# A change to a kernel

A Trainium2 kernel in Tile. Each change is traced through the code before it is run; then its result is given, and at the end why.

## The reference

~~~python
import math
import jax, jax.numpy as jnp
from jax import lax
import numpy as np
D_MODEL = 2048
BATCH = 1
SEQ = 512
DEPTH = 1
SGU_WIDTH = D_MODEL // 2
SGU_CHUNK = 128
SGU_GROUPS = 8
SGU_GROUP_DIM = SGU_WIDTH // SGU_GROUPS
HY_WIDTH = D_MODEL // 2
HY_ORDER = 2
HY_SHORT = 3
HY_EMB = 33
HY_BANDS = (HY_EMB - 1) // 2
HY_FILTER_HIDDEN = 64
HY_DIRS = 2
HY_DECAY_TARGET = 1e-2
HY_FAST_DECAY = 0.3
HY_SLOW_DECAY = 1.5
HY_FILTER_INIT_SCALE = 0.05
N_BRANCHES = 2
D_FF = 4 * D_MODEL
IN_WIDTH = 2 * SGU_WIDTH + (HY_ORDER + 1) * HY_WIDTH + N_BRANCHES * D_MODEL
N_MOD = 6
DEEPNORM_ALPHA = (2.0 * DEPTH) ** 0.25
DEEPNORM_BETA = (8.0 * DEPTH) ** -0.25
LN_EPS = 1e-5
kernel_name = "hybrid_gmlp_hyena_deepnorm_adaln_block"
def layer_norm(x, g, b):
    xf = x.astype(jnp.float32)
    mu = jnp.mean(xf, axis=-1, keepdims=True)
    var = jnp.mean(jnp.square(xf - mu), axis=-1, keepdims=True)
    y = (xf - mu) * lax.rsqrt(var + LN_EPS) * g.astype(jnp.float32) + b.astype(jnp.float32)
    return y.astype(x.dtype)
def spatial_gating(u, v, ln_g, ln_b, w_s, b_s):
    bsz, s, _ = v.shape
    n_chunks = s // SGU_CHUNK
    vn = layer_norm(v, ln_g, ln_b).reshape(bsz, n_chunks, SGU_CHUNK, SGU_GROUPS, SGU_GROUP_DIM)
    mixed = jnp.einsum('gqp,bnpgc->bnqgc', w_s, vn) + b_s.T[None, None, :, :, None]
    return u * mixed.reshape(bsz, s, SGU_WIDTH)
def short_conv(z, w, b):
    s = z.shape[1]
    pad = HY_SHORT // 2
    zp = jnp.pad(z, ((0, 0), (pad, HY_SHORT - 1 - pad), (0, 0)))
    return sum(w[j] * zp[:, j:j + s] for j in range(HY_SHORT)) + b
def hyena_filters(L, w1, b1, w2, b2, freq, w3):
    f32 = jnp.float32
    t = jnp.linspace(0.0, 1.0, L, dtype=f32)[:, None]
    omega = 2.0 * math.pi * jnp.arange(L, dtype=f32)[:, None] / L
    bands = jnp.linspace(1e-4, HY_BANDS - 1, HY_BANDS, dtype=f32)[None, :]
    feats = jnp.concatenate([t, jnp.cos(bands * omega), -jnp.sin(bands * omega)], axis=-1)
    fr = freq.astype(f32)
    h = jnp.sin(fr * (feats @ w1.astype(f32) + b1.astype(f32)))
    h = jnp.sin(fr * (h @ w2.astype(f32) + b2.astype(f32)))
    h = h @ w3.astype(f32)
    min_decay = math.log(HY_DECAY_TARGET) / HY_SLOW_DECAY
    max_decay = math.log(HY_DECAY_TARGET) / HY_FAST_DECAY
    deltas = jnp.abs(jnp.linspace(min_decay, max_decay, HY_WIDTH, dtype=f32))
    window = jnp.exp(-t * deltas)
    return h.reshape(L, HY_DIRS, HY_ORDER, HY_WIDTH) * window[:, None, None, :]
def two_sided_spectrum(h_fwd, h_bwd):
    L, ch = h_fwd.shape
    k = jnp.concatenate([h_fwd.at[0].add(h_bwd[0]), jnp.zeros((1, ch), h_fwd.dtype), h_bwd[:0:-1]], axis=0)
    return jnp.fft.rfft(k, axis=0)
def fft_long_conv(u, k_spec, skip):
    L = u.shape[1]
    uf = u.astype(jnp.float32)
    y = jnp.fft.irfft(jnp.fft.rfft(uf, n=2 * L, axis=1) * k_spec[None], n=2 * L, axis=1)[:, :L]
    return (y + uf * skip.astype(jnp.float32)).astype(u.dtype)
def hyena(z, conv_w, conv_b, w1, b1, w2, b2, freq, w3, skip):
    z = short_conv(z, conv_w, conv_b)
    v, x1, x2 = jnp.split(z, HY_ORDER + 1, axis=-1)
    filt = hyena_filters(z.shape[1], w1, b1, w2, b2, freq, w3)
    y = v
    for n, gate in enumerate((x1, x2)):
        k_spec = two_sided_spectrum(filt[:, 0, n], filt[:, 1, n])
        y = gate * fft_long_conv(y, k_spec, skip[n])
    return y
def setup_inputs(seed: int = 0) -> dict:
    key = jax.random.key(seed)
    keys = iter(jax.random.split(key, 40))
    D = D_MODEL
    L = DEPTH
    def nrm(shape, scale):
        return jax.random.normal(next(keys), shape, jnp.float32) * scale
    return {
        "x": nrm((BATCH, SEQ, D), 1.0),
        "c": nrm((BATCH, D), 1.0),
        "w_ada": nrm((L, D, N_MOD * D), 0.5 * D ** -0.5),
        "b_ada": nrm((L, N_MOD * D), 0.02),
        "w_in": nrm((L, D, IN_WIDTH), D ** -0.5),
        "b_in": nrm((L, IN_WIDTH), 0.02),
        "sgu_ln_g": 1.0 + nrm((L, SGU_WIDTH), 0.05),
        "sgu_ln_b": nrm((L, SGU_WIDTH), 0.02),
        "sgu_w": nrm((L, SGU_GROUPS, SGU_CHUNK, SGU_CHUNK), SGU_CHUNK ** -0.5),
        "sgu_b": 1.0 + nrm((L, SGU_GROUPS, SGU_CHUNK), 0.1),
        "hy_conv_w": nrm((L, HY_SHORT, (HY_ORDER + 1) * HY_WIDTH), HY_SHORT ** -0.5),
        "hy_conv_b": nrm((L, (HY_ORDER + 1) * HY_WIDTH), 0.02),
        "hy_w1": nrm((L, HY_EMB, HY_FILTER_HIDDEN), HY_EMB ** -0.5),
        "hy_b1": nrm((L, HY_FILTER_HIDDEN), 0.1),
        "hy_w2": nrm((L, HY_FILTER_HIDDEN, HY_FILTER_HIDDEN), HY_FILTER_HIDDEN ** -0.5),
        "hy_b2": nrm((L, HY_FILTER_HIDDEN), 0.1),
        "hy_freq": 1.0 + nrm((L, HY_FILTER_HIDDEN), 0.1),
        "hy_w3": nrm((L, HY_FILTER_HIDDEN, HY_DIRS * HY_ORDER * HY_WIDTH), HY_FILTER_INIT_SCALE * HY_FILTER_HIDDEN ** -0.5),
        "hy_skip": nrm((L, HY_ORDER, HY_WIDTH), 0.5),
        "w_branch_a": nrm((L, SGU_WIDTH, D), DEEPNORM_BETA * SGU_WIDTH ** -0.5),
        "w_branch_b": nrm((L, HY_WIDTH, D), DEEPNORM_BETA * HY_WIDTH ** -0.5),
        "w_o": nrm((L, D, D), DEEPNORM_BETA * D ** -0.5),
        "b_o": nrm((L, D), 0.02),
        "ln1_g": 1.0 + nrm((L, D), 0.05),
        "ln1_b": nrm((L, D), 0.02),
        "w_m1": nrm((L, D, D_FF), DEEPNORM_BETA * D ** -0.5),
        "b_m1": nrm((L, D_FF), 0.02),
        "w_m2": nrm((L, D_FF, D), DEEPNORM_BETA * D_FF ** -0.5),
        "b_m2": nrm((L, D), 0.02),
        "ln2_g": 1.0 + nrm((L, D), 0.05),
        "ln2_b": nrm((L, D), 0.02),
    }
def reference(x, c, w_ada, b_ada, w_in, b_in, sgu_ln_g, sgu_ln_b, sgu_w, sgu_b,
              hy_conv_w, hy_conv_b, hy_w1, hy_b1, hy_w2, hy_b2, hy_freq, hy_w3, hy_skip,
              w_branch_a, w_branch_b, w_o, b_o, ln1_g, ln1_b,
              w_m1, b_m1, w_m2, b_m2, ln2_g, ln2_b):
    split_pts = [SGU_WIDTH, 2 * SGU_WIDTH, 2 * SGU_WIDTH + (HY_ORDER + 1) * HY_WIDTH]
    cond = jax.nn.silu(c)
    for l in range(DEPTH):
        mod = (cond @ w_ada[l] + b_ada[l])[:, None, :]
        sh1, sc1, g1, sh2, sc2, g2 = jnp.split(mod, N_MOD, axis=-1)
        h = x * (1.0 + sc1) + sh1
        z = h @ w_in[l] + b_in[l]
        z_u, z_v, z_h, z_g = jnp.split(z, split_pts, axis=-1)
        y_a = spatial_gating(jax.nn.gelu(z_u, approximate=False), jax.nn.gelu(z_v, approximate=False),
                             sgu_ln_g[l], sgu_ln_b[l], sgu_w[l], sgu_b[l]) @ w_branch_a[l]
        y_b = hyena(z_h, hy_conv_w[l], hy_conv_b[l], hy_w1[l], hy_b1[l], hy_w2[l], hy_b2[l],
                    hy_freq[l], hy_w3[l], hy_skip[l]) @ w_branch_b[l]
        gate_a, gate_b = jnp.split(jax.nn.sigmoid(z_g), N_BRANCHES, axis=-1)
        mix = (gate_a * y_a + gate_b * y_b) @ w_o[l] + b_o[l]
        x = layer_norm(DEEPNORM_ALPHA * x + g1 * mix, ln1_g[l], ln1_b[l])
        h = x * (1.0 + sc2) + sh2
        f = jnp.square(jax.nn.relu(h @ w_m1[l] + b_m1[l])) @ w_m2[l] + b_m2[l]
        x = layer_norm(DEEPNORM_ALPHA * x + g2 * f, ln2_g[l], ln2_b[l])
    return x
_drawn_inputs = setup_inputs
def setup_inputs(seed=0):
    import zlib
    import numpy as np
    out = dict(_drawn_inputs(seed))
    spreads = {}
    factors = {'b_ada': 7.731,
     'b_in': 8.0,
     'sgu_ln_g': 64.0,
     'sgu_ln_b': 200.0,
     'sgu_b': 64.0,
     'hy_conv_w': 2.674,
     'hy_conv_b': 8.0,
     'hy_w1': 4.505,
     'hy_b1': 8.0,
     'hy_w2': 3.888,
     'hy_b2': 8.0,
     'hy_freq': 8.0,
     'hy_w3': 3.717,
     'hy_skip': 2.926,
     'b_o': 45.618,
     'ln1_b': 2.839,
     'b_m1': 8.0,
     'b_m2': 8.0,
     'ln2_b': 2.772}
    for name, (base, spread) in spreads.items():
        noise = np.random.default_rng([zlib.crc32(name.encode()), seed]).standard_normal(out[name].shape)
        drawn = base * np.exp(spread * noise) if base else spread * noise
        out[name] = __import__('jax').numpy.asarray(drawn.astype(out[name].dtype))
    for name, factor in factors.items():
        out[name] = (out[name] * factor).astype(out[name].dtype)
    return out
~~~

## The kernel

This version passes the check below. Parts that the changes do not touch are left out, as marked.

~~~python
import math
from contextlib import ExitStack
import numpy as np
import concourse.bass as bass
import concourse.tile as tile
from concourse import mybir
from concourse._compat import with_exitstack
from concourse.masks import make_identity
F32 = mybir.dt.float32
F32R = mybir.dt.float32r
AF = mybir.ActivationFunctionType
OP = mybir.AluOpType
PSUM = bass.MemoryType.PSUM
DRAM = bass.MemoryType.DRAM
P = 128
D = 2048
L = 512
KC = D // P
W = 1024
FF = 8192
SLAB = 8
NSLAB = FF // (SLAB * P)
HID = 64
EMB = 33
# ... lines 25 to 33 left out
def block_kernel(ctx: ExitStack, tc: tile.TileContext, t):
    nc = tc.nc
    const = ctx.enter_context(tc.tile_pool(name="const", bufs=1))
    heap = ctx.enter_context(tc.tile_pool(name="heap", bufs=39))
    actp = ctx.enter_context(tc.tile_pool(name="actp", bufs=KC))
    wts = ctx.enter_context(tc.tile_pool(name="wts", bufs=3))
    small = ctx.enter_context(tc.tile_pool(name="small", bufs=2))
    dram = ctx.enter_context(tc.tile_pool(name="dram", bufs=1, space=DRAM))
    psum = ctx.enter_context(tc.tile_pool(name="psum", bufs=8, space=PSUM))
    ALL = slice(0, L)
    HALVES = slice(0, L // 2), slice(L // 2, L)
    def slot(name, dt=F32):
        return heap.tile([P, 512], dt, name=name, tag="slot")
    def slot_pair(name):
        return slot(name + "h", F32R), slot(name + "l", F32R)
    def act_pair(kc):
        both = actp.tile([P, 1024], F32R, name=f"act{kc}", tag="act")
        return both[:, 0:512], both[:, 512:1024]
    def bank(name):
        return psum.tile([P, 512], F32, name=name, tag="bank")
    def f32(ap):
        return ap.bitcast(F32)
    def load(dst, src):
        nc.sync.dma_start(dst, src)
        return dst
# ... lines 59 to 90 stand in the diff
            if w is None:
                self.done = True
                return
            raw = wts.tile([P, 1024], F32, name="wraw", tag="wraw")
            load(raw, w[cg, kp])
            self.raw.append((raw, (w.name, cg, kp)))
        def take(self, w, cg, kp):
            while self.raw and len(self.ready) <= self.ahead:
                raw, what = self.raw.pop(0)
                hi = wts.tile([P, 1024], F32R, name="whi", tag="whi")
                lo = wts.tile([P, 1024], F32R, name="wlo", tag="wlo")
                split(raw, hi, lo)
                self.ready.append((hi, lo, what))
                self.load()
            hi, lo, what = self.ready.pop(0)
            assert what == (w.name, cg, kp), (what, w.name, cg, kp)
            return hi, lo
    weights = Weights()
    background = []
    def dense_steps(out, w, cg, pairs, act, tok=ALL, by_token=False, stages=None, tail=False):
        n = tok.stop - tok.start
        full = [bank(f"d{i}") for i in range(4)]
        out.extend(b[:, :n] for b in full)
        def products(i, kp, hi, lo):
            for j in range(2):
                kc = 2 * kp + j
                ah, al = act[kc]
                first, last = kc == 0, kc == 2 * pairs - 1
# ... lines 119 to 129 left out
        kept = []
        for kp in range(pairs):
# ... lines 132 to 151 left out
    def dense(*args, **kw):
        out = []
        for _ in dense_steps(out, *args, **kw):
            pass
        return out
# ... lines 157 to 166 left out
    def cload(name, shape):
        return load(const.tile(list(shape), F32, name="c_" + name), t[name])
    hw1 = cload("hw1", (EMB, HID))
    featT = load(slot("featT")[:EMB], t["featT"])
    hcol = cload("hcol", (HID, 3))
    hw2 = cload("hw2", (HID, HID))
    bada = cload("bada", (P, 6, KC))
    cond = const.tile([P, D], F32, name="cond")
    for h in range(4):
        c_ = slice(512 * h, 512 * (h + 1))
# ... lines 177 to 179 left out
    inv_d = const.tile([P, 1], F32, name="inv_d")
    nc.vector.memset(inv_d, 1.0 / D)
    mean4 = const.tile([P, P], F32, name="mean4")
    nc.vector.memset(mean4, 1.0 / 512.0)
    dots = const.tile([P, 6, KC, 2], F32, name="dots")
    mod = const.tile([P, 6, KC], F32, name="mod")
    class Modulation:
        def __init__(self, order, room=lambda: 0):
            self.order, self.raw, self.room = [(m, kc, h) for m, kc in order for h in range(2)], [], room
        def load(self):
            early = sum(r[0] for r in self.raw)
            more = early < min(self.room(), 8)
            if self.order and (more or len(self.raw) - early < 3):
                m, kc, h = self.order.pop(0)
                if more:
                    raw = actp.tile([P, 1024], F32, name="araw", tag="act")
                else:
                    raw = wts.tile([P, 1024], F32, name="araw", tag="araw")
                load(raw, t["ada"][m, kc, h])
                self.raw.append((more, raw, m, kc, h))
        def step(self):
            _, raw, m, kc, h = self.raw.pop(0)
            nc.vector.scalar_tensor_tensor(raw, raw, 1.0, cond[:, 1024 * h:1024 * (h + 1)], op0=OP.mult,
                                           op1=OP.mult, accum_out=dots[:, m, kc, h:h + 1])
            if len(self.raw) < 8:
                self.load()
# ... lines 206 to 212 stand in the diff
        def __init__(self, w, x, hid, out):
            self.out = out[:HID]
            ps = bank("flt")
            nc.tensor.matmul(ps[:HID], w, x, start=True, stop=True)
            nc.scalar.activation(self.out, ps[:HID], AF.Identity, bias=hfb[:, hid:hid + 1], scale=hcol[:, 2:3])
        def finish(self):
            s, k, x = self.out, slot("sine_k")[:HID], slot("sine_x")[:HID]
            nc.vector.tensor_scalar(k, s, 1.0 / TWO_PI, MAGIC, op0=OP.mult, op1=OP.add)
            for c in (C1, C2, C3):
                nc.vector.tensor_scalar(x, k, -MAGIC, -c, op0=OP.add, op1=OP.mult)
                nc.vector.tensor_tensor(s, s, x, op=OP.add)
            nc.vector.tensor_scalar(s, s, math.pi, -math.pi, op0=OP.min, op1=OP.max)
            nc.scalar.activation(s, s, AF.Sin)
            return s
    def table(name, tiles):
        out = [load(slot(name), t[name][i]) for i in range(tiles)]
        def columns(k):
            return out[k // 4][:, k % 4 * P:(k % 4 + 1) * P]
        return columns
    class Forward:
        def __init__(self, src, cs):
            self.src, self.cs = src, cs
        def minus(self, out, a, b):
            if self.cs:
                nc.vector.scalar_tensor_tensor(out, a, -1.0, b, op0=OP.mult, op1=OP.add)
            else:
                nc.vector.tensor_tensor(out, a, b, op=OP.subtract)
        def even(self):
            ee = bank("f_ee")
            nc.tensor.matmul(ee, fc(4 * self.cs), self.src[0], start=True, stop=True)
            self.e0, self.ea = slot("bf_e0"), slot("bf_ea")
            nc.scalar.copy(self.e0, ee)
            self.eo = bank("f_eo")
            nc.tensor.matmul(self.eo, fc(4 * self.cs + 1), self.src[2], start=True, stop=True)
        def odd(self):
            self.o = []
            for cols in ((2, 3), (6, 8)) if self.cs == 0 else ((6, 7), (2, 9)):
                o = bank("f_o")
                for i, k in enumerate(cols):
                    nc.tensor.matmul(o, fc(k), self.src[2 * i + 1], start=(i == 0), stop=(i == 1))
                self.o.append(o)
        def sums(self, tiles):
            nc.vector.tensor_tensor(self.ea, self.e0, self.eo, op=OP.add)
            self.minus(self.e0, self.e0, self.eo)
            for half, e in enumerate((self.ea, self.e0)):
                o = self.o[half]
                nc.vector.tensor_tensor(tiles[half], e, o, op=OP.add)
                self.minus(tiles[2 + half], e, o)
# ... lines 261 to 292 stand in the diff
                ps = bank("flt")
# ... lines 294 to 315 stand in the diff
        hi, lo = act_pair(kc)
        sc, sh = mod[:, 1, kc:kc + 1], mod[:, 0, kc:kc + 1]
        nc.scalar.activation(hi, xt, AF.Identity, bias=sh, scale=sc)
# ... lines 319 to 383 stand in the diff
            n = 8 * which + 4 * hf + i
            z, y = slot("hz"), slot("hy")
            nc.scalar.activation(z, ps[i], AF.Identity, bias=bin_c[:, 16 + n:17 + n], scale=1.0)
            nc.scalar.activation(y, ps[i], AF.Identity, bias=cb[:, n:n + 1], scale=hcw[:, n, 1:2])
            nc.vector.scalar_tensor_tensor(y[:, 1:], z[:, :L - 1], hcw[:, n, 0:1], y[:, 1:],
                                           op0=OP.mult, op1=OP.add)
            nc.vector.scalar_tensor_tensor(y[:, :L - 1], z[:, 1:], hcw[:, n, 2:3], y[:, :L - 1],
# ... lines 391 to 396 stand in the diff
            nc.tensor.transpose(ps[:, i * P:(i + 1) * P], src[i].rearrange("c (p k) -> c k p", k=4)[:, cl, :], ident)
        x = slot("tok")
        nc.scalar.copy(x, ps)
        dst.append(x)
    class Conv:
        def __init__(self, o, hf):
            self.o, self.hf, self.u, self.c, self.s, self.k = o, hf, [], [], [], []
        def odd(self):
            self.fw = [Forward(self.u, cs) for cs in range(2)]
            got = []
            for cs in range(2):
                one, three, x, y = bank("f_1"), bank("f_3"), slot("odd"), slot("odd")
                nc.tensor.matmul(three, fc(4 * cs + 3), self.u[3], start=True, stop=True)
                nc.scalar.copy(x, three)
                nc.tensor.matmul(one, fc(4 * cs + 2), self.u[1], start=True, stop=True)
                nc.vector.tensor_tensor(y, one, x, op=OP.add)
                nc.vector.tensor_tensor(x, one, x, op=OP.subtract)
                got.append((y, x))
            (ca, sb), (sa, cb) = got
            self.fw[0].o, self.fw[1].o = (ca, cb), (sa, sb)
        def even(self, cs):
            fw, out = self.fw[cs], (self.c, self.s)[cs]
            fw.even()
# ... lines 420 to 427 stand in the diff
            ck, sk = self.k[i]
            c_, s_, x = self.c[i], self.s[i], slot("prod")
            nc.vector.tensor_tensor(x, s_, sk, op=OP.mult)
            nc.vector.tensor_tensor(sk, c_, sk, op=OP.mult)
            nc.vector.tensor_tensor(c_, c_, ck, op=OP.mult)
            nc.vector.tensor_tensor(s_, s_, ck, op=OP.mult)
            nc.vector.tensor_tensor(c_, c_, x, op=OP.subtract)
            nc.vector.tensor_tensor(s_, s_, sk, op=OP.add)
        def fold(self, part):
            def both(a, b):
                s = slot("sum")
                nc.vector.tensor_tensor(s, a, b, op=OP.add)
                nc.vector.tensor_tensor(a, a, b, op=OP.subtract)
                return s, a
            if part < 2:
                x = (self.c, self.s)[part]
                a, am = both(x[0], x[2])
                b, bm = both(x[1], x[3])
            if part == 0:
                self.ce, self.co = both(a, b)
                self.ca, self.cb = am, bm
            elif part == 1:
                self.so, self.se = both(am, bm)
                self.sa, self.sb = a, b
            else:
                x1, x3 = both(self.ca, self.sb)
                y1, y3 = both(self.sa, self.cb)
                self.y = (self.ce, self.se), (x1, y1), (self.co, self.so), (x3, y3)
    COLUMN = 0, 2, 1, 3
    def inverse(y, cl, gate, dst):
        ps = bank("inv")
        for cs in range(2):
            nc.tensor.matmul(ps, ic(4 * cs + COLUMN[cl]), y[cl][cs], start=(cs == 0), stop=(cs == 1))
# ... lines 461 to 472 stand in the diff
        bh, bl = slot_pair("B")
        split(gate, bh, bl)
        Bp.append((bh, bl))
    def do(f, *args):
        return lambda: f(*args)
    c1, c2 = [Conv(0, hf) for hf in range(2)], [Conv(1, hf) for hf in range(2)]
    xg = [], []
    def into(conv, src):
        return {1: [do(to_tokens, src, cl, conv.u) for cl in range(2)],
                2: [do(to_tokens, src, cl, conv.u) for cl in range(2, 4)],
                3: [do(conv.odd)], 4: [do(conv.even, 0), do(conv.fetch, 0)], 5: [do(conv.even, 1), do(conv.fetch, 1)],
                6: [do(conv.times, 0), do(conv.fetch, 2)], 7: [do(conv.times, 1), do(conv.fetch, 3)]}
    def between(conv):
        return {0: [do(conv.times, 2)], 1: [do(conv.times, 3)], 2: [do(conv.fold, 0)], 3: [do(conv.fold, 1)],
                4: [do(conv.fold, 2)]}
    def out_of(conv, gate, dst, after):
        return {1: [do(to_tokens, gate, cl, dst) for cl in range(2)],
                2: [do(to_tokens, gate, cl, dst) for cl in range(2, 4)],
                3: [lambda: [inverse(conv.y, cl, dst[cl], got) for cl in (0, 2)]],
                4: [lambda: [inverse(conv.y, cl, dst[cl], got) for cl in (1, 3)], lambda: after.u.extend(dst)],
                6: [do(after.odd)], 7: [do(after.even, 0)]}
    def merged(*parts):
        out = {}
        for p_ in parts:
            for k, v in p_.items():
# ... lines 498 to 523 stand in the diff
        for i in range(4):
            n = 40 + 16 * branch + 4 * cg + i
            s_ = slot("sg")
# ... lines 527 to 535 stand in the diff
            mix.append(sg[i])
    zv = [[None, None] for _ in range(4)]
    mv = const.tile([P, 4, 2], F32, name="mv")
    st = const.tile([P, 4, 2, 6], F32, name="st")
    for hf in range(2):
        bb = load(slot("bvb"), t["b_v"][hf:hf + 1].broadcast_to([P, 512]))
        ps = dense(t["w_in"], 2 + hf, 8, h1, by_token=True)
        for i in range(4):
            zv[i][hf] = slot(f"zv{i}{hf}")
            nc.vector.tensor_tensor(zv[i][hf], ps[i], bb, op=OP.add)
        for i in range(4):
            nc.scalar.activation(zv[i][hf], zv[i][hf], AF.Gelu)
        for i in range(4):
            nc.vector.bn_stats(st[:, i, hf], zv[i][hf])
    def normed():
        for i in range(4):
            nc.vector.bn_aggr(mv[:, i], st[:, i])
        return rstd_of(mv[:, :, 1])
    def norm_rows(hf):
        return [load(slot("sln"), t[n][hf:hf + 1].broadcast_to([P, 512])) for n in ("sgu_g", "sgu_lb")]
    def norm(hf, i):
        (lg, lb), z = ln_rows[hf], zv[i][hf]
        nc.vector.tensor_scalar(z, z, mv[:, i, 0:1], rv[:, i:i + 1], op0=OP.subtract, op1=OP.mult)
        nc.vector.tensor_tensor(z, z, lg, op=OP.mult)
        nc.vector.tensor_tensor(z, z, lb, op=OP.add)
    def rows(hf):
# ... lines 562 to 565 left out
        ps = bank("mix")
# ... lines 567 to 573 left out
    mixed = [], []
# ... lines 575 to 577 left out
    stages = {1 + i: [do(norm, 0, i)] for i in range(4)}
    stages.update({5: [do(norm, 1, 0)], 6: [do(norm, 1, 1), do(rows, 0)], 7: [do(norm, 1, 2), do(norm, 1, 3)]})
    sg = gate(0, 0, stages)
    for hf in range(2):
        stages = {k: [do(spatial, k // 3, i, mixed[k // 3]) for i in (2 * (k % 3) - 2, 2 * (k % 3) - 1)]
# ... lines 583 to 585 left out
        ps = dense(t["w_in"], hf, 8, h1, stages=stages)
# ... lines 587 to 598 left out
    for cg in range(4):
        if cg:
            sg = gate(0, cg)
        ps = dense(t["w_a"], cg, 4, Ap,
                   stages={k: [do(parts, 3 * k + j) for j in range(3)] for k in range(4)} if cg == 3 else None)
# ... lines 604 to 610 left out
    for kc in range(12, KC):
        parts(kc)
    class Norm:
# ... lines 614 to 616 left out
        def first(self, chunks):
# ... lines 618 to 626 left out
        def add(self, chunks, fresh=False, tok=ALL):
# ... lines 628 to 638 left out
        def sums(self, tok):
            ps = bank("ln_ps")
            for k, acc in enumerate((self.s, self.s2)):
                for i in range(2):
                    c0 = tok.start + i * P
                    nc.tensor.matmul(ps[:, 2 * k + i:2 * k + i + 1], acc[:, c0:c0 + P], inv_d, start=True, stop=True)
            m = small.tile([P, 4], F32, name="ln_m", tag="ln_m")
            nc.vector.tensor_copy(m, ps[:, 0:4])
            v = small.tile([P, 2], F32, name="ln_v", tag="ln_v")
            nc.vector.tensor_mul(v, m[:, 0:2], m[:, 0:2])
            nc.vector.tensor_tensor(v, m[:, 2:4], v, op=OP.subtract)
            nc.vector.tensor_scalar(v, v, 0.0, None, op0=OP.max)
            r = rstd_of(v)
            nc.vector.scalar_tensor_tensor(m[:, 0:2], m[:, 0:2], -1.0, r, op0=OP.mult, op1=OP.mult)
            self.cols = r, m
# ... lines 654 to 672 left out
    gbo, a2, s2, ag, ab = (lnc[:, i] for i in range(5))
# ... lines 674 to 687 left out
    def add_to(ln, ps, gate_, cg, count, tok=ALL):
# ... lines 689 to 717 left out
    for cg in range(4):
        stages = {2: [do(residual, 4 * cg + i) for i in range(4)]}
# ... lines 720 to 735 left out
    def hidden(ps, n0, f, tok=ALL):
# ... lines 737 to 757 left out
    w1, w2 = t["w_m1"], t["w_m2"]
    n1 = SLAB // 4
    for s in range(NSLAB):
        f = []
        for cg in range(n1):
# ... lines 763 to 768 left out
            else:
                stages = {k: [do(skip_path, 2 * k + j) for j in range(2)] for k in range(8)} if n0 == 4 else None
# ... lines 771 to 776 left out
        for cg in range(3):
            stages = {}
            if cg == 1:
                stages = {2: [do(first_group, ln2)], 3: [(lambda n=n: ln2.shifted(r1[n])) for n in range(4, 8)]}
            if cg == 2:
                stages = {k: [(lambda n=n: ln2.shifted(r1[n])) for n in range(8 + 2 * k, 10 + 2 * k)] for k in range(4)}
            add_to(ln2, dense(w2, 4 * s + cg, SLAB // 2, f, stages=stages), g2, cg, cg > 0)
        add_to(ln2, dense(w2, 4 * s + 3, SLAB // 2, f, HALVES[0], tail=True), g2, 3, True, HALVES[0])
        ps = dense(w2, 4 * s + 3, SLAB // 2, f, HALVES[1], tail=True,
                   stages={1: [do(ln2.sums, HALVES[0])], "tail": [do(ln2.spread, HALVES[0])] + [
# ... lines 787 to 798 left out
def _transforms():
# ... lines 800 to 803 left out
    fwd = np.zeros((3, 128, 512), np.float32)
# ... lines 805 to 809 left out
    return fwd, inv
def _features():
# ... lines 812 to 815 left out
    arg = (bands * omega).astype(f)
    feats = np.concatenate([tt, np.cos(arg), -np.sin(arg)], axis=-1).astype(f)
    lo, hi = math.log(1e-2) / 1.5, math.log(1e-2) / 0.3
    deltas = np.abs(np.linspace(lo, hi, W)).astype(f)[None, :]
    win = np.exp((-tt * deltas).astype(f)).astype(f)
    return np.ascontiguousarray(feats.T), win
def _blocks(w, pairs_last=True):
    k, n = w.shape
    a = w.reshape(k // 256, 2, 128, n // 512, 512).transpose(3, 0, 2, 1, 4)
    return np.ascontiguousarray(a).reshape(n // 512, k // 256, 128, 1024)
def _layout(x, c, w_ada, b_ada, w_in, b_in, sgu_ln_g, sgu_ln_b, sgu_w, sgu_b,
            hy_conv_w, hy_conv_b, hy_w1, hy_b1, hy_w2, hy_b2, hy_freq, hy_w3, hy_skip,
            w_branch_a, w_branch_b, w_o, b_o, ln1_g, ln1_b,
            w_m1, b_m1, w_m2, b_m2, ln2_g, ln2_b):
    con = np.ascontiguousarray
    col = lambda v: con(v.reshape(-1, 128).T)
    feats, win = _features()
    fwd, inv = _transforms()
# ... lines 834 to 840 stand in the diff
    a["skip"] = con(hy_skip[0].reshape(2, 2, 512))
    a["xT"] = con(x[0].T).reshape(KC, 128, L)
    a["ada"] = con(w_ada[0].T.reshape(6, KC, 128, 2, 1024).transpose(0, 1, 3, 2, 4))
    a["bada"] = con(b_ada[0].reshape(6, KC, 128).transpose(2, 0, 1))
    a["w_in"] = _blocks(w_in[0])
    a["bin"] = col(b_in[0])
    a["b_v"] = con(b_in[0][W:2 * W]).reshape(2, 512)
    cw = np.concatenate([hy_conv_w[0], hy_conv_b[0][None]], axis=0)
    a["hcw"] = con(cw.reshape(4, 24, 128).transpose(2, 1, 0))
    a["sgu_g"], a["sgu_lb"] = con(sgu_ln_g[0]).reshape(2, 512), con(sgu_ln_b[0]).reshape(2, 512)
    a["sgu_w"] = con(sgu_w[0].reshape(2, 4, 128, 128).transpose(0, 3, 1, 2)).reshape(2, 128, 512)
    a["sgu_b"] = con(sgu_b[0]).reshape(2, 512)
    a["w_a"], a["w_b"], a["w_o"] = _blocks(w_branch_a[0]), _blocks(w_branch_b[0]), _blocks(w_o[0])
    vecs = np.stack([b_o[0], ln1_g[0], ln1_b[0], b_m2[0], ln2_g[0], ln2_b[0]])
    a["cols"] = con(vecs.reshape(6, KC, 128).transpose(2, 0, 1))
    a["w_m1"], a["bm1"] = _blocks(w_m1[0]), col(b_m1[0])
    m2 = w_m2[0].reshape(NSLAB, SLAB // 2, 2, 128, 4, 512).transpose(0, 4, 1, 3, 2, 5)
    a["w_m2"] = con(m2).reshape(NSLAB * 4, SLAB // 2, 128, 1024)
# ... lines 859 to 874 left out
~~~

## The check

Each version is built for the chip and then run in the instruction-level simulator with its race detector on. The run must end, and the outputs must be finite and agree with the reference within bounds. A version can fail by a data race, a semaphore race, a deadlock, NaN or inf, wrong values, a read of memory that it has not written, or a refusal by the build. The simulator fills memory that was never written with NaN and refuses most reads of bytes that still belong to an earlier tile. Tile gives a tile its slot at its first write; tiles of one tag take their slots in the order in which the code first writes them, while other ready work may be reordered; a deadlock over slots is found when the kernel is built. The race detector takes semaphore waits and drains, with what follows from them, as order. Queue order serves between TensorE's matmuls and transposes, except in the row-tile case below; on another engine it does not order a compute instruction's write after an earlier compute instruction's read, whatever the distance. It also counts as data races, when nothing orders them, two engines on one PSUM bank and 32-partition quadrant, reads included; two matmuls from different row tiles of one tiling mode into one bank and quadrant; and two Pool instructions in which different Q7 cores both read or both write the same 16 partitions, the cores being counted from each operand's start partition. A wait on an engine's compute instruction covers its earlier compute instructions. Most reads of SBUF or PSUM bytes last written under another tensor's name are refused, padding included.

## Change 1, to the kernel above

~~~diff
--- before.py
+++ after.py
@@ -59,32 +59,40 @@
     def split(src, hi, lo):
         nc.scalar.copy(hi, src)
         nc.vector.tensor_tensor(lo, src, f32(hi), op=OP.subtract)
-    def groups():
-        w_in = t["w_in"]
-        for cg in range(4, 10):
-            yield w_in, cg, 8
-        for cg in range(4):
-            yield w_in, 14 + cg, 8
-            yield t["w_b"], cg, 4
-        for cg in (2, 3, 10, 0, 1):
-            yield w_in, cg, 8
-        for cg in range(4):
-            yield t["w_a"], cg, 4
-            if cg < 3:
-                yield w_in, 11 + cg, 8
-        for cg in (0, 1, 2, 3, 3):
-            yield t["w_o"], cg, 8
-        for s in range(NSLAB):
-            n = SLAB // 4
-            if s == 0:
-                yield t["w_m1"], 0, 8
-            for cg in range(n):
-                yield t["w_m1"], s * n + cg, 8
-            for cg in (0, 1, 2, 3) if s < NSLAB - 1 else (0, 1, 2, 3, 3):
-                yield t["w_m2"], s * 4 + cg, SLAB // 2
+    def blocks():
+        w_in, w_o, w1, w2 = t["w_in"], t["w_o"], t["w_m1"], t["w_m2"]
+        for kp in range(8):
+            for cg in (4, 5):
+                yield w_in, cg, kp
+        def groups():
+            for cg in (6, 7, 8, 9, 14):
+                yield w_in, cg
+            for cg in range(4):
+                if cg < 3:
+                    yield w_in, 15 + cg
+                yield t["w_b"], cg
+            for cg in (2, 3, 10, 0, 1):
+                yield w_in, cg
+            for cg in range(4):
+                yield t["w_a"], cg
+                if cg < 3:
+                    yield w_in, 11 + cg
+            for cg in (0, 1, 2, 3, 3):
+                yield w_o, cg
+            for s in range(NSLAB):
+                n = SLAB // 4
+                if s == 0:
+                    yield w1, 0
+                for cg in range(n):
+                    yield w1, s * n + cg
+                for cg in (0, 1, 2, 3) if s < NSLAB - 1 else (0, 1, 2, 3, 3):
+                    yield w2, s * 4 + cg
+        for w, cg in groups():
+            for kp in range(w.shape[1]):
+                yield w, cg, kp
     class Weights:
         def __init__(self):
-            self.blocks = ((w, cg, kp) for w, cg, n in groups() for kp in range(n))
+            self.blocks = blocks()
             self.raw, self.ready, self.ahead, self.done = [], [], 1, False
         def load(self):
             w, cg, kp = next(self.blocks, (None, 0, 0))
@@ -206,7 +214,7 @@
     def mod_sum(m, kc):
         nc.vector.tensor_tensor(mod[:, m, kc], dots[:, m, kc, 0], dots[:, m, kc, 1], op=OP.add)
         nc.vector.tensor_tensor(mod[:, m, kc], mod[:, m, kc], bada[:, m, kc], op=OP.add)
-    spec = dram.tile([2, 4, 2, P, 512], F32, name="spec")
+    spec = dram.tile([2, 2, 4, 2, P, 512], F32, name="spec")
     hfb = const.tile([HID, 2], F32, name="hfb")
     nc.vector.tensor_scalar(hfb, hcol[:, 0:2], hcol[:, 2:3], None, op0=OP.mult)
     class Sine:
@@ -261,32 +269,36 @@
     PARTS = [(o, hf, cs) for o, hf in ((1, 1), (1, 0), (0, 0), (0, 1)) for cs in range(2)]
     class Filters:
         def __init__(self):
-            self.one = Sine(hw1, featT, 0, slot("sine")).finish()
+            self.one = Sine(hw1, featT, 0, slot("sine"))
             self.a2 = slot("sine")
             nc.gpsimd.memset(self.a2[HID:], 0.0)
             nc.gpsimd.memset(self.a2[HID:HID + 1, 0:1], 1.0)
-            self.stores, self.kept = [], {}
+            self.stores, self.kept, self.win = [], {}, []
         def middle(self):
-            self.two = Sine(hw2, self.one, 1, self.a2)
+            self.two = Sine(hw2, self.one.finish(), 1, self.a2)
         def ready(self):
             self.two.finish()
             self.a2 = self.a2.rearrange("h (p k) -> h k p", k=4)
         def fetch(self, n):
             o, hf, cs = PARTS[n]
             if cs == 0:
-                self.w = [slot("w3") for _ in range(2)]
+                w = [slot("w3") for _ in range(2)]
                 for d in range(2):
-                    load(self.w[d][:HID], t["w3"][o, hf, d])
-                self.sum = slot("w3p")
-                load(self.sum[HID:HID + 1], t["skip"][o, hf:hf + 1])
-            if n in (0, 2, 6):
-                self.win = [load(slot("win"), t["win"][hf, cl]) for cl in range(4)]
-        def taps(self, n):
-            cs = n % 2
-            if cs == 0:
+                    load(w[d][:HID], t["w3"][o, hf, d])
+                both = slot("w3p")
+                load(both[HID:HID + 1], t["skip"][o, hf:hf + 1])
+                self.raw = w, both
+            if n == 0:
+                for i in (2, 3, 0, 1):
+                    self.win.append(load(actp.tile([P, 1024], F32, name="win", tag="act"), t["win"][i]))
+        def mixed(self, n):
+            if n % 2 == 0:
+                self.w, self.sum = self.raw
                 wf, wb = (w[:HID] for w in self.w)
                 nc.gpsimd.tensor_tensor(self.sum[:HID], wf, wb, op=OP.add)
                 nc.gpsimd.tensor_tensor(wf, wf, wb, op=OP.subtract)
+        def taps(self, n):
+            hf, cs = PARTS[n][1:]
             k, w = (HID, self.w[0]) if cs else (HID + 1, self.sum)
             self.src = []
             for cl in range(4):
@@ -294,22 +306,24 @@
                 nc.tensor.matmul(ps, self.a2[:k, cl, :], w[:k], start=True, stop=True)
                 x = slot("flt")
                 nc.scalar.copy(x, ps)
-                nc.gpsimd.tensor_tensor(x, x, self.win[cl], op=OP.mult)
+                win = self.win[2 * (1 - hf) + cl // 2][:, cl % 2 * 512:(cl % 2 + 1) * 512]
+                nc.gpsimd.tensor_tensor(x, x, win, op=OP.mult)
                 self.src.append(x)
+        def store(self):
             for dst, x in self.stores:
                 nc.sync.dma_start(dst, x)
             self.stores = []
-        def transform(self, n, tiles=()):
+        def transform(self, n):
             o, hf, cs = PARTS[n]
-            sp = list(tiles) or [slot("spec") for _ in range(4)]
-            if o:
-                self.stores = [(spec[hf, i, cs], sp[i]) for i in range(4)]
+            sp = [slot("spec") for _ in range(4)]
+            if o or hf:
+                self.stores.extend((spec[o, hf, i, cs], sp[i]) for i in range(4))
             else:
                 self.kept[hf, cs] = sp
             fw = Forward(self.src, cs)
             fw.even()
             fw.odd()
-            return lambda: fw.sums(sp)
+            fw.sums(sp)
     h1 = []
     def first_input(kc, xt):
         mod_sum(slice(0, 2), kc)
@@ -319,65 +333,6 @@
         nc.scalar.activation(xt, xt, AF.Identity, bias=sh, scale=sc)
         nc.gpsimd.tensor_tensor(lo, xt, f32(hi), op=OP.subtract)
         h1.append((hi, lo))
-    flt = Filters()
-    for h in range(4):
-        c_ = cond[:, 512 * h:512 * (h + 1)]
-        s_ = slot("silu")
-        nc.scalar.activation(s_, c_, AF.Sigmoid)
-        nc.vector.tensor_tensor(c_, c_, s_, op=OP.mult)
-    for m in (1, 4):
-        nc.vector.tensor_scalar(bada[:, m], bada[:, m], 1.0, None, op0=OP.add)
-    ada = Modulation(((m, kc) for kc in range(KC) for m in range(2)), lambda: KC - 2 - len(h1))
-    for _ in range(4):
-        ada.load()
-    def x_chunk(kc):
-        return load(slot("xT"), t["xT"][kc]) if kc < KC else None
-    xt = [x_chunk(0)]
-    flt.middle()
-    for _ in range(4):
-        ada.step()
-    xt.append(x_chunk(1))
-    for _ in range(4):
-        ada.load()
-    flt.fetch(0)
-    first_input(0, xt[0])
-    flt.ready()
-    weights.load()
-    ps_v = []
-    group = dense_steps(ps_v, t["w_in"], 4, 8, h1)
-    fw = None
-    for m in range(KC // 2):
-        kc = 2 * m + 1
-        xt.append(x_chunk(kc + 1))
-        for _ in range(4):
-            ada.step()
-        first_input(kc, xt[kc])
-        xt.append(x_chunk(kc + 2))
-        if m == 0:
-            weights.load()
-            weights.load()
-        next(group)
-        if fw is not None:
-            fw()
-        flt.taps(m)
-        if m < KC // 2 - 1:
-            flt.fetch(m + 1)
-        if m == 0:
-            fc = table("fwd", 3)
-        if m < KC // 2 - 1:
-            for _ in range(4):
-                ada.step()
-            first_input(kc + 1, xt[kc + 1])
-            fw = flt.transform(m)
-        if m == 1:
-            bin_c = cload("bin", (P, 72))
-            hcw = cload("hcw", (P, 24, 4))
-            cb = const.tile([P, 24], F32, name="cb")
-        if m == 4:
-            nc.vector.tensor_tensor(cb, hcw[:, :, 1], bin_c[:, 16:40], op=OP.mult)
-            nc.vector.tensor_tensor(cb, cb, hcw[:, :, 3], op=OP.add)
-    weights.ahead = 2
-    next(group, None)
     def short_conv(ps, which, hf):
         out = []
         for i in range(4):
@@ -391,6 +346,68 @@
                                            op0=OP.mult, op1=OP.add)
             out.append(y)
         return out
+    flt = Filters()
+    silu = [slot("silu") for _ in range(4)]
+    quarters = [cond[:, 512 * h:512 * (h + 1)] for h in range(4)]
+    for s_, c_ in zip(silu, quarters):
+        nc.scalar.activation(s_, c_, AF.Sigmoid)
+    ada = Modulation(((m, kc) for kc in range(KC) for m in range(2)), lambda: KC - 2 - len(h1) - len(flt.win))
+    for _ in range(3):
+        ada.load()
+    flt.fetch(0)
+    flt.middle()
+    for s_, c_ in zip(silu, quarters):
+        nc.vector.tensor_tensor(c_, c_, s_, op=OP.mult)
+    for m in (1, 4):
+        nc.vector.tensor_scalar(bada[:, m], bada[:, m], 1.0, None, op0=OP.add)
+    flt.ready()
+    xt = []
+    def x_load():
+        if len(xt) < KC:
+            xt.append(load(slot("xT"), t["xT"][len(xt)]))
+    def x_chunk():
+        x_load()
+        for _ in range(4):
+            ada.step()
+        first_input(len(h1), xt[len(h1)])
+    x_load()
+    fc = table("fwd", 3)
+    for _ in range(5):
+        ada.load()
+    flt.mixed(0)
+    flt.taps(0)
+    for n in range(8):
+        if n < 6:
+            flt.fetch(n + 2)
+        if n < 7:
+            flt.mixed(n + 1)
+            flt.taps(n + 1)
+        x_chunk()
+        if n < 7:
+            flt.store()
+        flt.transform(n)
+        if n >= 5:
+            weights.load()
+    flt.win = []
+    ps_v = [], []
+    two = [dense_steps(ps, t["w_in"], 4 + i, 8, h1) for i, ps in enumerate(ps_v)]
+    yv = []
+    for kp in range(8):
+        x_chunk()
+        for i, group in enumerate(two):
+            next(group)
+            if kp == 7:
+                next(group, None)
+                yv.append(short_conv(ps_v[i], 0, i))
+        if kp == 1:
+            bin_c = cload("bin", (P, 72))
+            hcw = cload("hcw", (P, 24, 4))
+            cb = const.tile([P, 24], F32, name="cb")
+        if kp == 4:
+            nc.vector.tensor_tensor(cb, hcw[:, :, 1], bin_c[:, 16:40], op=OP.mult)
+            nc.vector.tensor_tensor(cb, cb, hcw[:, :, 3], op=OP.add)
+    flt.store()
+    weights.ahead = 2
     def to_tokens(src, cl, dst):
         ps = bank("tr")
         for i in range(4):
@@ -420,8 +437,8 @@
             out.extend([slot("fw"), slot("fw"), *fw.o])
             fw.sums(out)
         def fetch(self, i):
-            if self.o:
-                self.k.append([load(slot("spec"), spec[self.hf, i, cs]) for cs in range(2)])
+            if self.o or self.hf:
+                self.k.append([load(slot("spec"), spec[self.o, self.hf, i, cs]) for cs in range(2)])
             else:
                 self.k.append([flt.kept[self.hf, cs][i] for cs in range(2)])
         def times(self, i):
@@ -461,12 +478,12 @@
         nc.vector.tensor_tensor(gate, ps, gate, op=OP.mult)
         dst.append(gate)
     Bp = []
-    def inverse_T(y, i, gate):
+    def inverse_T(conv, i, gate):
         s = slice(i * P, (i + 1) * P)
         ps = bank("inv2")
         for cl in range(4):
             for cs in range(2):
-                nc.tensor.matmul(ps[:, cl * P:(cl + 1) * P], y[cl][cs][:, s], ic(4 * cs + COLUMN[cl]),
+                nc.tensor.matmul(ps[:, cl * P:(cl + 1) * P], conv.y[cl][cs][:, s], ic(4 * cs + COLUMN[cl]),
                                  start=(cs == 0), stop=(cs == 1))
         g = gate.rearrange("c (p k) -> c p k", k=4)
         nc.vector.tensor_tensor(g, ps.rearrange("c (k p) -> c p k", k=4), g, op=OP.mult)
@@ -498,26 +515,19 @@
                 out.setdefault(k, []).extend(v)
         return out
     got = []
-    yv0 = short_conv(ps_v, 0, 0)
-    def last_filter():
-        pairs = [wts.tile([P, 1024], F32, name="spec", tag="araw") for _ in range(2)]
-        flt.transform(7, [x[:, 512 * i:512 * (i + 1)] for x in pairs for i in range(2)])()
-    yv1 = short_conv(dense(t["w_in"], 5, 8, h1, stages=merged({0: [last_filter]}, into(c1[0], yv0))), 0, 1)
-    yx0 = short_conv(dense(t["w_in"], 6, 8, h1, stages=merged(between(c1[0]), into(c1[1], yv1))), 1, 0)
+    yx0 = short_conv(dense(t["w_in"], 6, 8, h1, stages=into(c1[0], yv[0])), 1, 0)
+    yx1 = short_conv(dense(t["w_in"], 7, 8, h1, stages=merged(between(c1[0]), into(c1[1], yv[1]))), 1, 1)
     ic = table("inv", 2)
-    yx1 = short_conv(dense(t["w_in"], 7, 8, h1, stages=merged(
-        between(c1[1]), out_of(c1[0], yx0, xg[0], c2[0]))), 1, 1)
     def last(conv):
         return {1: [do(conv.even, 1), do(conv.fetch, 0)], 2: [do(conv.times, 0), do(conv.fetch, 1)],
                 3: [do(conv.times, 1), do(conv.fetch, 2)], 4: [do(conv.times, 2), do(conv.fetch, 3)],
                 5: [do(conv.times, 3)], 6: [do(conv.fold, 0)], 7: [do(conv.fold, 1), do(conv.fold, 2)]}
-    x20 = short_conv(dense(t["w_in"], 8, 8, h1, stages=merged(last(c2[0]), out_of(c1[1], yx1, xg[1], c2[1]))), 2, 0)
-    x21 = short_conv(dense(t["w_in"], 9, 8, h1, stages=merged(
-        last(c2[1]), {2 + i: [(lambda i=i: inverse_T(c2[0].y, i, x20[i]))] for i in range(4)})), 2, 1)
+    def back(conv, gates, first):
+        return {first + i: [do(inverse_T, conv, i, gates[i])] for i in range(4)}
+    x20 = short_conv(dense(t["w_in"], 8, 8, h1, stages=merged(
+        between(c1[1]), out_of(c1[0], yx0, xg[0], c2[0]))), 2, 0)
+    x21 = short_conv(dense(t["w_in"], 9, 8, h1, stages=merged(last(c2[0]), out_of(c1[1], yx1, xg[1], c2[1]))), 2, 1)
     ada = Modulation((m, kc) for m in (2, 4, 3, 5) for kc in range(KC))
-    for _ in range(3):
-        ada.load()
-    background.extend([ada.step] * 128)
     def gate(branch, cg, stages=None):
         ps = dense(t["w_in"], 10 + 4 * branch + cg, 8, h1, stages=stages)
         out = []
@@ -527,9 +537,15 @@
             nc.scalar.activation(s_, ps[i], AF.Sigmoid, bias=bin_c[:, n:n + 1], scale=1.0)
             out.append(s_)
         return out
+    gates = [gate(1, 0, merged(last(c2[1]), back(c2[0], x20, 2)))]
+    for _ in range(3):
+        ada.load()
+    background.extend([ada.step] * 96 + [lambda: (ada.step(), ada.step())] * 16)
     mix = []
     for cg in range(4):
-        sg = gate(1, cg, {2 + i: [(lambda i=i: inverse_T(c2[1].y, i, x21[i]))] for i in range(4)} if cg == 0 else None)
+        if cg < 3:
+            gates.append(gate(1, cg + 1, back(c2[1], x21, 1) if cg == 0 else None))
+        sg = gates.pop(0)
         ps = dense(t["w_b"], cg, 4, Bp)
         for i in range(4):
             nc.vector.tensor_tensor(sg[i], sg[i], ps[i], op=OP.mult)
@@ -834,7 +850,7 @@
     a = {}
     a["c"] = con(c)
     a["featT"], a["fwd"], a["inv"] = feats, fwd, inv
-    a["win"] = con(win.reshape(128, 4, 2, 512).transpose(2, 1, 0, 3))
+    a["win"] = con(win.reshape(128, 2, 2, 2, 512).transpose(3, 1, 0, 2, 4)).reshape(4, 128, 1024)
     a["hw1"], a["hw2"] = con(hy_w1[0]), con(hy_w2[0])
     a["hcol"] = con(np.stack([hy_b1[0], hy_b2[0], hy_freq[0]], axis=1))
     a["w3"] = con(hy_w3[0].reshape(HID, 2, 2, 2, 512).transpose(2, 3, 1, 0, 4))
~~~

### Trace

1. The hunks, in the diff's order.
 - `blocks()` replaces `groups()`: `w_in` 4 and 5 alternate by `kp`, the order of later groups changes, and the pair count comes from `w.shape[1]`.
 - `spec` gains a leading index of 2.
 - `Filters`: `finish()` moves to `middle`; windows become four `[P, 1024]` tiles of tag "act"; `mixed` and `store` are split from `taps`; `transform` runs `fw.sums(sp)` itself.
 - The start-up loop is rewritten, with `short_conv` moved ahead of it: eight filter trips, then eight trips of two interleaved dense groups (eight PSUM banks).
 - `Conv.fetch` reads `spec[o, hf, ...]`; `inverse_T` takes the conv.
 - Stage schedules, gates and `background` change.
 - `_layout` repacks `win`.

2. Weight order. The kp loop calls `next` on group 4, then group 5, as `blocks` yields (4,0),(5,0),(4,1)... Three `weights.load()` calls (n = 5, 6, 7) fill the three `wraw` buffers. Afterwards come dense 6, 7, 8, 9, gate 14, then 15, w_b 0, 16, w_b 1, 17, w_b 2, w_b 3. The code runs `gate(1,0)`, then at cg 0 `gate(1,1)` and w_b 0, and at cg 3 only w_b 3. The assert in `take` is met. `w.shape[1]` is 8 for `w_in`, `w_o` and `w_m1`, and 4 for `w_a`, `w_b` and `w_m2`. The body of `dense_steps` is left out; the old loop also called `next` eight times and once more.

3. Window layout. Row l = 4p + cl. `reshape(128,2,2,2,512)` gives p, cl//2, cl%2, hf, column; the transpose and reshape give tile 2*hf + cl//2, with columns starting at (cl%2)*512. Loads run in the order (2,3,0,1), so list entry 0 is hf 1, cl//2 = 0. The read `2 * (1 - hf) + cl // 2` gives 0 for hf 1, cl 0, and 2 for hf 0, cl 0. Both are right.

4. Tag "act", 16 buffers. Could the windows with early `araw` and `h1` overfill it? Three `araw`, four windows and five `araw` make 12. At h1 = 2, room is 14 - 2 - 4 = 8, so 8 + 4 + 2 = 14, and the new `act2` makes 15. At h1 = 3, room is 7 and popped early tiles are not all replaced. After `flt.win = []` room is 14 - len(h1). An early load leaves early + h1 at most 14; two more chunks reach 16 at most, and eight steps by then have popped every older raw from a list of at most eight. `wts` tag `araw` holds at most three. No overfill.

5. PSUM. In the kp loop the two groups hold 4 + 4 = 8 banks, and `x_chunk` uses none. The filter banks were last read earlier in the code. At kp 7 `short_conv` evacuates group 4 and then group 5 before any "tr" bank is written. This closes.

6. Filter data through the loop, first trip. Before the loop `flt.mixed(0)` and `flt.taps(0)` run; `taps` does `self.src = []` and appends four tiles: `self.src` holds part 0. Trip n = 0: `flt.fetch(2)`, `flt.mixed(1)`, `flt.taps(1)`. That last call does `self.src = []` again and fills it with part 1: `wf - wb` (cs = 1, K = HID, no skip row). Then `x_chunk()`, `flt.store()`, `flt.transform(0)`.

7. Which tiles does `transform(0)` transform? Its body reads `fw = Forward(self.src, cs)`, with `cs` from `PARTS[0]`, so 0, and `self.src` now part 1's tiles. Does anything keep the part 0 list? `transform` has no argument other than `n`; no line saves `self.src`, and `Forward.__init__` binds the list only when `transform` builds it, after the rebinding. Part 0's tiles are never read.

8. Middle trip n = 3: `taps(4)` rebinds `self.src` to part 4, (0,0), cs 0. `transform(3)` then takes cs 1 of order 1, hf 0, and stores the sine table of part 4's taps in `spec[1, 0, i, 1]`. Trip n = 6: `taps(7)`, then `transform(6)` transforms part 7's tiles. Trip n = 7: no further `taps`, so `transform(7)` reads part 7's tiles, correctly. Seven of eight spectrum parts come from the wrong filter taps.

9. Old code for comparison: `flt.taps(m)` was followed in the same trip by `fw = flt.transform(m)`, which built `Forward` before the next `taps`. The change moved `taps(n + 1)` ahead of `transform(n)` without a second list.

10. Could the wrong spectra fail to matter? For the even parts the cosine spectrum of h_fwd + h_bwd, with the skip in row 0, is replaced by a cosine transform of h_fwd - h_bwd with no skip, so the skip term is lost. For n = 1, 3, 5 the sine spectrum comes from another half's or order's sum filter. `hy_skip` is scaled by 2.926. These spectra multiply every channel in both convolutions, feed `w_b` and reach the output through `mix`. The values stay finite, since every tile read is fully written.

11. Does something stop the build earlier? Heap slots of 39, in code order. End of the filter loop: `fc` 3, `kept` 8, pending stores 4 + 4, `src` 4, `bf_e0` and `bf_ea` 2, `xT` 2, so 27. At kp 7, `yv` 8 and one z over `fc` 3, `kept` 8, pending 8 and `xT` 2 give about 30. During `gate(1, 0)` at stage 1: c2[0].y 8, x20 4, c2[1] about 14, x21 4, tables 5, near 35. At w_b cg 2: Bp 16, mix 8, sg 8, so 32. No cycle shows.

12. Sequence of `spec`. Stores of parts 6 and 7 are written by `flt.store()` after the kp loop; the first `c1[1].fetch` comes in dense 7, later in code, and Tile orders the DRAM write before the read. `kept` covers only o = 0, hf = 0, matching `if self.o or self.hf`. `mixed(2)` at n = 1 uses the set fetched at n = 0.

13. Remaining places. `background` has 96 + 16 doubled = 128 steps for 4*16*2 loads. `win` products stay on GpSimd with SBUF operands only; the Trainium skill's PSUM page bars that engine from PSUM, and `ps` is copied by ScalarE first. `cb` is computed at kp 4 and used at kp 7.

14. Weighing: slots, banks, weight order and window layout close. The rebinding of `self.src` is certain on every schedule, because it happens as the Python code builds the kernel. The build and run should end, with finite outputs that miss the reference: wrong values are forecast.

Verdict before the run: it gives wrong values (chance of passing: 3 in 100).

### Result

The version gave wrong values.

~~~text
output 0 (1, 512, 2048): relative error 9.131e-01 (under 2e-2 is asked for); farthest at (0, 468, 1706): -10.129254341125488 for 0.3908592164516449
~~~

## Trying a fix

Step 7 found the fault. The relative error 9.131e-01 against 2e-2, with -10.129 for 0.3909 at (0, 468, 1706), fits `transform(n)` reading part n + 1's `self.src`. Each part's list must survive until its own transform, so a queue keeps the change's early `taps`.

~~~diff
--- before.py
+++ after.py
@@ -274,5 +274,5 @@
             nc.gpsimd.memset(self.a2[HID:], 0.0)
             nc.gpsimd.memset(self.a2[HID:HID + 1, 0:1], 1.0)
-            self.stores, self.kept, self.win = [], {}, []
+            self.stores, self.kept, self.win, self.parts = [], {}, [], []
         def middle(self):
             self.two = Sine(hw2, self.one.finish(), 1, self.a2)
@@ -301,5 +301,6 @@
             hf, cs = PARTS[n][1:]
             k, w = (HID, self.w[0]) if cs else (HID + 1, self.sum)
-            self.src = []
+            src = []
+            self.parts.append(src)
             for cl in range(4):
                 ps = bank("flt")
@@ -309,5 +310,5 @@
                 win = self.win[2 * (1 - hf) + cl // 2][:, cl % 2 * 512:(cl % 2 + 1) * 512]
                 nc.gpsimd.tensor_tensor(x, x, win, op=OP.mult)
-                self.src.append(x)
+                src.append(x)
         def store(self):
             for dst, x in self.stores:
@@ -321,5 +322,5 @@
             else:
                 self.kept[hf, cs] = sp
-            fw = Forward(self.src, cs)
+            fw = Forward(self.parts.pop(0), cs)
             fw.even()
             fw.odd()
~~~

Each `taps` queues its list and each `transform` pops the oldest, so part n meets `PARTS[n]`. Two lists now live together: eight slots. Trip 6 holds about 31 of the 39 heap slots (tables 3, `kept` 8, lists 8, new spectra 4, temporaries 2, `xT` 2, weights and `a2` 4), so no slot deadlock is expected. A second value error hidden behind the first remains possible, though the window layout, weight pairing and `spec` indices recount correctly. Chance of passing: 90 in 100.

The patched version passed the check.

The run confirms that queued lists give right values on the simulator; the patched version was not run on a chip. It cures the fault and keeps the early `taps`, at the price of four more live slots. The forecast's "about 31" is an overcount: `taps(7)` ends the use of weights and `a2` before `transform(6)`, and one `xT` tile is then left, so 26. No other printed place needs mending.

## Why change 1 failed

The rule comes from the code: an attribute names the list bound last when the Python builds the kernel. In the earlier passing kernel `flt.transform(m)` built its `Forward` before the next `taps`. The code settles that a chip would be harmed too, since the program itself names the wrong tiles (not run).

The trace in hindsight. The trace's forecast was right. Step 7 decided it, and steps 8 and 10 name the parts correctly. Three side facts are false. Step 9's "followed in the same trip" holds for m 0 to 6; the old `transform(7)` ran in `last_filter`. Step 11 counts "`xT` 2" at kp 7, but `len(xt) < KC` stops the last load, so at most one is held and the sum is 29 at most. Its "`xT` 2" at the end of the filter loop is also one too many: nine chunks are loaded and eight used by then, so the sum there is 26, not 27. Step 2 notes that the body of `dense_steps` is left out, and step 11's "about 14" is an estimate. The failing run ended with finite output, and the patched version, holding one more part's taps, passed; that settles the doubts over slots, banks and weight order.

To carry over. When a change software-pipelines a loop so that a producer runs one trip ahead of its consumer, check each object attribute that passes data between them: one that the next producer call rebinds before the consumer has read it hands the consumer the wrong tiles.
